# A change to a kernel

A Trainium2 kernel in raw Bass. Each change is traced through the code before it is run; then its result is given, and at the end why.

## The inputs

From the reference program:

~~~python
D_MODEL = 1024
BATCH = 1
SEQ = 256
DEPTH = 2
RET_HEADS = 4
RET_DK = 64
RET_DV = 64
RET_CHUNK = 128
ROPE_BASE = 10000.0
RWKV_HEADS = 6
RWKV_HEAD = 64
RWKV_W = RWKV_HEADS * RWKV_HEAD
DECAY_LORA = 64
AAA_LORA = 64
GATE_LORA = 128
RWKV_GN_EPS = 64e-5
GLA_HEADS = 4
GLA_DK = 48
GLA_DV = 96
GLA_GATE_LORA = 16
GLA_GATE_NORMALIZER = 16.0
GLA_CHUNK = 64
D_MIX = RET_HEADS * RET_DV + RWKV_W + GLA_HEADS * GLA_DV
PEER_HEADS = 8
PEER_NKEYS = 128
PEER_NEXPERTS = PEER_NKEYS * PEER_NKEYS
PEER_QDIM = 256
PEER_QHALF = PEER_QDIM // 2
PEER_TOPK = 16
PEER_BLOCK = 128
NORM_EPS = 1e-6
HEAD_NORM_EPS = 1e-5
RET_SIZES = (RET_HEADS * RET_DK, RET_HEADS * RET_DK, RET_HEADS * RET_DV, RET_HEADS * RET_DV)
RWKV_SIZES = (RWKV_W, RWKV_W, RWKV_W, DECAY_LORA, AAA_LORA, GATE_LORA)
GLA_SIZES = (GLA_HEADS * GLA_DK, GLA_HEADS * GLA_DK, GLA_HEADS * GLA_DV, GLA_GATE_LORA, GLA_HEADS * GLA_DV)
GROUP_SIZES = (sum(RET_SIZES), sum(RWKV_SIZES), sum(GLA_SIZES))
def setup_inputs(seed: int = 0) -> dict:
    key = jax.random.key(seed)
    ks = iter(jax.random.split(key, 32))
    nrm = lambda shape, scale: jax.random.normal(next(ks), shape, jnp.float32) * scale
    L = DEPTH
    return {
        "x": nrm((BATCH, SEQ, D_MODEL), 1.0),
        "norm_mix": 1.0 + nrm((L, D_MODEL), 0.02),
        "norm_ffn": 1.0 + nrm((L, D_MODEL), 0.02),
        "norm_final": 1.0 + nrm((D_MODEL,), 0.02),
        "w_in": nrm((L, D_MODEL, D_IN), D_MODEL ** -0.5),
        "w_out": nrm((L, D_MIX, D_MODEL), D_MIX ** -0.5),
        "rwkv_mu": jax.random.uniform(next(ks), (L, sum(RWKV_SIZES)), jnp.float32),
        "rwkv_w_up": nrm((L, DECAY_LORA, RWKV_W), 0.5 * DECAY_LORA ** -0.5),
        "rwkv_w_bias": jax.random.uniform(next(ks), (L, RWKV_W), jnp.float32, -6.0, 1.0),
        "rwkv_a_up": nrm((L, AAA_LORA, RWKV_W), AAA_LORA ** -0.5),
        "rwkv_a_bias": nrm((L, RWKV_W), 0.5),
        "rwkv_g_up": nrm((L, GATE_LORA, RWKV_W), GATE_LORA ** -0.5),
        "rwkv_k_k": 0.85 + nrm((L, RWKV_W), 0.1),
        "rwkv_k_a": 1.0 + nrm((L, RWKV_W), 0.1),
        "rwkv_r_k": nrm((L, RWKV_HEADS, RWKV_HEAD), 0.1),
        "rwkv_ln_w": 1.0 + nrm((L, RWKV_W), 0.02),
        "rwkv_ln_b": nrm((L, RWKV_W), 0.02),
        "gla_gk_up": nrm((L, GLA_GATE_LORA, GLA_HEADS * GLA_DK), GLA_GATE_LORA ** -0.5),
        "gla_gk_bias": nrm((L, GLA_HEADS * GLA_DK), 0.5),
        "gla_norm_w": 1.0 + nrm((L, GLA_HEADS * GLA_DV), 0.02),
        "peer_w_q": nrm((L, D_MODEL, PEER_HEADS * PEER_QDIM), D_MODEL ** -0.5),
        "peer_sub_keys": nrm((L, PEER_HEADS, 2, PEER_NKEYS, PEER_QHALF), PEER_QHALF ** -0.5),
        "peer_u": nrm((L, PEER_NEXPERTS, D_MODEL), D_MODEL ** -0.5),
        "peer_v": nrm((L, PEER_NEXPERTS, D_MODEL), PEER_TOPK ** -0.5),
    }
def setup_inputs(seed=0):
    import zlib
    import numpy as np
    out = dict(_drawn_inputs(seed))
    spreads = {}
    factors = {'norm_final': 9.046,
     'rwkv_ln_w': 2.903,
     'rwkv_ln_b': 3.049,
     'gla_norm_w': 2.971,
     'norm_ffn': 3.118}
    for name, (base, spread) in spreads.items():
        noise = np.random.default_rng([zlib.crc32(name.encode()), seed]).standard_normal(out[name].shape)
        drawn = base * np.exp(spread * noise) if base else spread * noise
        out[name] = __import__('jax').numpy.asarray(drawn.astype(out[name].dtype))
    for name, factor in factors.items():
        out[name] = (out[name] * factor).astype(out[name].dtype)
    return out
~~~

## The kernel

This version passes the check below. Parts that the changes do not touch are left out, as marked.

~~~python
from contextlib import ExitStack
import numpy as np
import concourse.bass as bass
from concourse import mybir
F32 = mybir.dt.float32
F32R = mybir.dt.float32r
U32 = mybir.dt.uint32
F16 = mybir.dt.float16
I32 = mybir.dt.int32
ALU = mybir.AluOpType
ACT = mybir.ActivationFunctionType
AX = mybir.AxisListType
P = 128
S = 256
# ... lines 15 to 23 left out
N_IN = 15
N_CH = 8
N_OUT = 4
# ... lines 27 to 38 left out
Q_LOAD = N_IN + N_OUT
N_RING = Q_LOAD + PH
SPLIT = [*range(N_IN), *range(Q_LOAD, N_RING)]
# ... lines 42 to 62 left out
def trunk(nc, x_in, w_in, w_out, cols, small, rows, norm_final, w_q, keys, u_t, v_t, const, xconst, out):
    with ExitStack() as ctx:
# ... lines 65 to 67 left out
        def sem(name, per_layer=True):
            s = ctx.enter_context(nc.semaphore(name))
            if per_layer:
                layer_sems.append(s)
            return s
        X = sb("x_res", [P, NT, D])
        HT = sb("h_t", [P, DC, S])
        HTH = sb("h_t_hi", [P, DC, S], F32R)
        HTL = sb("h_t_lo", [P, DC, S], F32R)
        RING = sb("w_ring", [P, 2, 2048])
        EH = sb("expert_hi", [P, 4, 512], F32R)
        EL = sb("expert_lo", [P, 4, 512], F32R)
        AH = sb("act_hi", [P, 2, S], F32R)
        AL = sb("act_lo", [P, 2, S], F32R)
        KONST = sb("const_sb", [P, N_CONST])
        ROWC = sb("row_consts", [P, 2, TOPK])
        COLS = sb("cols_sb", [P, N_COLS])
        IDXQ = sb("idx_quads", [P, S // 4, 8], F16)
        GATET = sb("gate_t", [P, S])
        GATEL = sb("gate_t_lo", [P, S])
        IOTAH = sb("iota_half", [P, P], F16)[:, :]
        HOTX = sb("hot_extra", [P, 1024])
        STAT = sb("stat", [P, 96])
        BIGW = 128 * S
        BIG = sb("big", [P, BIGW])
        PS = ctx.enter_context(nc.psum_tensor("ps", [P, 8, 512], F32))
        ident = KONST[:, K_ID:K_ID + 128]
        iota = KONST[:, K_IOTA:K_IOTA + 128]
        used = [0]
        def big(n):
            a = used[0]
            used[0] += n
            assert used[0] <= BIGW, used[0]
            return BIG[:, a:a + n]
        XC = big(N_XCONST)
        HN = big(NT * D).rearrange("p (t d) -> p t d", t=NT)
        SM = big(N_SMALL)
        ROWS = big(1152)
        RAW = big(2 * 2 * 257).rearrange("p (s b n) -> p s b n", s=2, b=2)
        FM = big(12 * S).rearrange("p (b n) -> p b n", b=12)
        SIGA = big(CT * 2 * S).rearrange("p (c k n) -> p c k n", c=CT, k=2)
        decays = used[0]
        CUM = big(CT * NT * 129).rearrange("p (c k n) -> p c k n", c=CT, k=NT)
        E1 = big(CT * NT * 129).rearrange("p (c k n) -> p c k n", c=CT, k=NT)
        E2 = big(CT * S).rearrange("p (c n) -> p c n", c=CT)
        BTOK = BIG[:, decays:decays + 384]
        KTOK = BIG[:, decays + 384:decays + 768]
        XU = BIG[:, decays + 768:decays + 1536].rearrange("p (a n) -> p a n", a=2)
        STATE = BIG[:, decays + 1536:decays + 1728].rearrange("p (c n) -> p c n", c=CT)
        AR = big(CT * NT * 256).rearrange("p (c k m n) -> p c k m n", c=CT, k=NT, m=2)
        BT = big(CT * S).rearrange("p (c n) -> p c n", c=CT)
        KT = big(CT * S).rearrange("p (c n) -> p c n", c=CT)
        KKN = big(CT * S).rearrange("p (c n) -> p c n", c=CT)
        TMP = big(CT * S).rearrange("p (c n) -> p c n", c=CT)
        MASKED = big(12 * 512).rearrange("p (u m n) -> p u m n", u=12, m=4)
        fm_flat = FM.rearrange("p b n -> p (b n)")
        TI = fm_flat[:, 0:768].rearrange("p (u n) -> p u n", u=12)
        TB = fm_flat[:, 768:1536].rearrange("p (u n) -> p u n", u=12)
        TT = fm_flat[:, 1536:3072].rearrange("p (u n) -> p u n", u=12)
        Y = SIGA.rearrange("p c k n -> p (c k n)")[:, 0:768].rearrange("p (u n) -> p u n", u=12)
        LOWS = XC[:, X_LOW:X_LOW + 768].rearrange("p (n a b) -> p n a b", n=6, a=2)
        UPS = XC[:, X_UP:X_UP + 768].rearrange("p (n a b) -> p n a b", n=6, a=2)
        LOWB, UPF, EYEB = LOWS[:, :, 0, :], UPS[:, :, 0, :], LOWS[:, 1, 1, :]
        UPB = UPF[:, 0]
        VTOK = KKN.rearrange("p c n -> p (c n)").rearrange("p (k n) -> p k n", k=NT)
        GG = RAW.rearrange("p s b n -> p (s b n)")[:, 0:780].rearrange("p (k n) -> p k n", k=NT)
# ... lines 134 to 139 stand in the diff
        mflat = MASKED.rearrange("p u m n -> p (u m n)")
        ROT = mflat[:, 0:1024].rearrange("p (t g h c) -> p t g h c", t=NT, g=8, h=2)
        QKT = mflat[:, 1024:2048].rearrange("p (b n) -> p b n", b=4)
        SCR = mflat[:, 2048:3584].rearrange("p (h n) -> p h n", h=RH)
        RTMP = mflat[:, 3584:4096].rearrange("p (t n) -> p t n", t=NT)
        GE = mflat[:, 4096:5120].rearrange("p (s b n) -> p s b n", s=2, b=2)
        GACC = BIG[:, decays:decays + 1536].rearrange("p (t h n) -> p t h n", t=3, h=GH)
        GAC = BIG[:, decays + 1728:decays + 2240].rearrange("p (t h n) -> p t h n", t=NT, h=GH)
        RSQ = HOTX[:, 0:512].rearrange("p (t n) -> p t n", t=NT)
# ... lines 149 to 154 stand in the diff
        used[0] = SCRATCH * S
        SC = big(NT * 2048).rearrange("p (u n) -> p u n", u=32)
        SC2 = big(2048).rearrange("p (u n) -> p u n", u=16)
        assert used[0] % S == 0
        STAGE1 = used[0] // S
        VAL = big(32 * 16).rearrange("p (u n) -> p u n", u=32)
        IDX = big(32 * 16).rearrange("p (u n) -> p u n", u=32)
        IDXF = big(32 * 16).rearrange("p (u n) -> p u n", u=32)
        CAND = big(16 * NC).rearrange("p (u n) -> p u n", u=16)
        CAND2 = big(16 * NC).rearrange("p (u n) -> p u n", u=16)
        ROWKEY = big(256).rearrange("p (u n) -> p u n", u=16)
        ht_flat = HT[:, :, :].rearrange("p c n -> p (c n)")
        TOPV, POS, PICK, GATE, I1F, I2F, PICKI, COLN = (ht_flat[:, 256 * i:256 * (i + 1)].rearrange("p (u n) -> p u n", u=16) for i in range(8))
        ACTS = BIG[:, :].rearrange("p (e t) -> p e t", t=S)
        HOT = [v.bitcast(F16).rearrange("p (m n) -> p m n", m=16) for v in (ht_flat[:, 0:1024], ht_flat[:, 1024:2048], HOTX[:, :])]
        GATEH = HOTX[:, 0:128].bitcast(F16)
        DECODE = PS[:, 0:4, :].rearrange("p b n -> p (b n)").rearrange("p (m u n) -> p m u n", m=8, u=16)
        DIAG = HOTX[:, 768:1024].rearrange("p (t n) -> p t n", t=NT)
        SQUARES = [HN, BIG[:, 0:NT * D].rearrange("p (t d) -> p t d", t=NT)]
        FROW = BIG[:, 0:D]
        YOUT = BIG[:, D:D + NT * D].rearrange("p (t d) -> p t d", t=NT)
        const_landed = sem("const_landed", False)
        rows_made = sem("rows_made", False)
        x_landed = [sem("x0_landed", False), sem("x1_landed", False)]
# ... lines 179 to 185 stand in the diff
        mixed = sem("mixed")
        zeros_ready = sem("zeros_ready")
        tanh_ready, lora_done, sig_ready = sem("tanh_ready"), sem("lora_done"), sem("sig_ready")
        cum_ready, exp_ready = sem("cum_ready"), sem("exp_ready")
        kksq_ready, kknorm_done, kkmax_ready, kksqrt_ready = sem("kksq_ready"), sem("kknorm_done"), sem("kkmax_ready"), sem("kksqrt_ready")
        kkr_ready, kkb_done, kk_out = sem("kkr_ready"), sem("kkb_done"), sem("kk_out")
        gg_done, gg_out = sem("gg_done"), sem("gg_out")
        rk_ready, ab_ready = sem("rk_ready"), sem("ab_ready")
        vtok_done, vtok_out = sem("vtok_done"), sem("vtok_out")
        unit_done, unit_out = sem("unit_done"), sem("unit_out")
        mrow_done = sem("mrow_done")
        ti_ready, tt_ready = sem("ti_ready"), sem("tt_ready")
        folded, eye_ready, tt_full = sem("folded"), sem("eye_ready"), sem("tt_full")
        y_done, y_out, z_done, z_out = sem("y_done"), sem("y_out"), sem("z_done"), sem("z_out")
        bk_done, bk_out = sem("bk_done"), sem("bk_out")
        chunk_x, chunk_x_out, chunk_u, chunk_u_out = sem("chunk_x"), sem("chunk_x_out"), sem("chunk_u"), sem("chunk_u_out")
        chunk_o, chunk_o_out, state_done, state_out = sem("chunk_o"), sem("chunk_o_out"), sem("state_done"), sem("state_out")
        var_ready, sd_ready = sem("var_ready"), sem("sd_ready")
        rot_ready, rot_done, rot_out = sem("rot_ready"), sem("rot_done"), sem("rot_out")
        score_done, score_out, ret_o, ret_o_out = sem("score_done"), sem("score_out"), sem("ret_o"), sem("ret_o_out")
        gk_done, gk_out, gln_ready = sem("gk_done"), sem("gk_out"), sem("gln_ready")
        gd_ready, ge_ready, gx_ready, gs_done, gs_out = sem("gd_ready"), sem("ge_ready"), sem("gx_ready"), sem("gs_done"), sem("gs_out")
        gla_o, gla_o_out = sem("gla_o"), sem("gla_o_out")
        gacc_zero, gacc_full = sem("gacc_zero"), sem("gacc_full")
        silu_ready, gcum_ready, sq_ready = sem("silu_ready"), sem("gcum_ready"), sem("sq_ready")
        hvar_ready, hsd_ready, hrstd_ready = sem("hvar_ready"), sem("hsd_ready"), sem("hrstd_ready")
        rwkv_affine = sem("rwkv_affine")
        mix_ready, rwkv_ready = sem("mix_ready"), sem("rwkv_ready")
        ot_done, ot_out = sem("ot_done"), sem("ot_out")
        res_done, res_out = sem("res_done"), sem("res_out")
        w_hi, w_lo, w_done = sem("w_hi"), sem("w_lo"), sem("w_done")
        q_out, sc_done, sc_out = sem("q_out"), sem("sc_done"), sem("sc_out")
        passed, arrived = sem("passed"), sem("layer_arrived")
        dve_step, act_step, pool_step = sem("dve_step"), sem("act_step"), sem("pool_step")
        gdiff_ready, gexp_ready, sel_ready, sel_done, sel_out = sem("gdiff_ready"), sem("gexp_ready"), sem("sel_ready"), sem("sel_done"), sem("sel_out")
        uring = [sem("u0_landed"), sem("u1_landed")]
        u_lo_pool = sem("u_lo_pool")
        u_hi, u_lo, u_done, u_act = sem("u_hi"), sem("u_lo"), sem("u_done"), sem("u_act")
        stage1_done, ones_ready, u_mul = sem("stage1_done"), sem("ones_ready"), sem("u_mul")
        hot_eq, hot_gate, quad_done, quad_out = (sem(n) for n in ("hot_eq", "hot_gate", "quad_done", "quad_out"))
        vring = [sem("v0_landed"), sem("v1_landed")]
        v_hi, v_lo, a_hi, a_lo, v_done = sem("v_hi"), sem("v_lo"), sem("a_hi"), sem("a_lo"), sem("v_done")
        v_top, peer_out = sem("v_top"), sem("peer_out")
        final_row, y_ready, y_scaled, stored = (sem(n, False) for n in ("final_row", "y_ready", "y_scaled", "stored"))
        ring_landed = [ring0_landed, ring1_landed]
        def lows_made(i, m):
            return w_lo, 4 * i + m + 1
# ... lines 233 to 239 stand in the diff
            if few:
                return (u_lo, 2 * (j - 1) + D_FEW.index(m) + 1) if m in D_FEW else (u_lo_pool, 8 + 6 * (j - 1) + P_MANY.index(m) + 1)
            if m in D_MANY:
                return u_lo, 2 * (FREE - 1) + 6 * (j - FREE) + D_MANY.index(m) + 1
            return u_lo_pool, 8 + 6 * (FREE - 1) + 2 * (j - FREE) + P_FEW.index(m) + 1
        block = ctx.enter_context(nc.Block())
        early = layer_sems[:layer_sems.index(sc_out) + 1]
        @block.sync
        def _(sp):
            def first_loads(l):
                sp.dma_start(COLS[:, :], cols[l]).then_inc(first_landed, 16)
                sp.dma_start(RING[:, 0, :], w_in[l, 0]).then_inc(first_landed, 16)
            def second_load(l):
                sp.dma_start(RING[:, 1, :], w_in[l, 1]).then_inc(second_landed, 16)
            for t in range(NT):
                sp.dma_start(X[:, t, :], x_in[0, t * P:(t + 1) * P, :]).then_inc(x_landed[t], 16)
            sp.dma_start(KONST[:, :], const).then_inc(const_landed, 16)
            first_loads(0)
            second_load(0)
            sp.sem_inc(go, 1)
            for l in range(L):
                sp.dma_start(XC, xconst).then_inc(params_landed, 16)
                sp.dma_start(SM, small[l]).then_inc(params_landed, 16)
                sp.dma_start(ROWS, rows[l].partition_broadcast(P)).then_inc(params_landed, 16)
                src = ([w_in[l, g] for g in range(N_IN)] + [w_out[l, g] for g in range(N_OUT)]
                       + [w_q[l, g] for g in range(PH)])
                for n in range(2, N_RING):
# ... lines 267 to 272 stand in the diff
                    i = n % 2
                    sp.wait_ge(*freed(n))
                    sp.dma_start(RING[:, i, :], u_t[l, i]).then_inc(uring[i], 16)
                def next_u(j, few):
                    for i in range(2):
                        sp.wait_ge(*u_lows_made(4 * i + 2, j - 1, few))
                        sp.wait_ge(*u_lows_made(4 * i + 3, j - 1, few))
                        sp.dma_start(RING[:, i, :], u_t[l, 2 * j + i]).then_inc(uring[i], 16)
                for i in range(2):
                    sp.wait_ge(u_lo_pool, 4 * i + 4)
                    sp.dma_start(RING[:, i, :], u_t[l, 2 + i]).then_inc(uring[i], 16)
                for j in range(2, FREE + 1):
                    next_u(j, True)
                for j in range(FREE + 1, N_BODY):
                    next_u(j, False)
                sp.wait_ge(passed, 4)
                for s in early:
                    sp.sem_clear(s)
                for i in range(2):
                    sp.wait_ge(*u_lows_made(4 * i + 2, N_BODY - 1, False))
                    sp.wait_ge(*u_lows_made(4 * i + 3, N_BODY - 1, False))
                    sp.dma_start(RING[:, i, :], v_t[l, i]).then_inc(vring[i], 16)
                with sp.Fori(1, 32) as j:
                    for i in range(2):
                        sp.wait_ge(v_lo, 8 * j + 4 * i - 4)
                        sp.dma_start(RING[:, i, :], v_t[l, 2 * j + i]).then_inc(vring[i], 16)
                if l == L - 1:
                    sp.wait_ge(a_lo, 4)
                    sp.dma_start(FROW, norm_final.partition_broadcast(P)).then_inc(final_row, 16)
                else:
                    sp.wait_ge(v_lo, 252)
                    first_loads(l + 1)
                    sp.wait_ge(v_lo, 256)
                    second_load(l + 1)
                    sp.wait_ge(arrived, 4)
                    for s in layer_sems:
                        if s not in early:
                            sp.sem_clear(s)
                    sp.sem_inc(go, 1)
            for t in range(NT):
                sp.wait_ge(y_ready, 2 * t + 2)
                sp.wait_ge(y_scaled, t + 1)
                sp.dma_start(out[0, t * P:(t + 1) * P, :], YOUT[:, t, :]).then_inc(stored, 16)
            sp.wait_ge(stored, 16 * NT)
        @block.tensor
        def _(pe):
            pe.wait_ge(const_landed, 16)
            def turn_h(k):
                for t in range(NT):
                    pe.wait_ge(diag_ready, NT * k + t + 1)
                    for c in range(DC):
                        mm = pe.matmul(PS[:, 4 - 4 * k + c // 2, c % 2 * S + t * P:c % 2 * S + (t + 1) * P], X[:, t, c * P:(c + 1) * P], DIAG[:, t, :],
                                       start=True, stop=True)
                        if t == NT - 1 and c % 2 == 1:
                            mm.then_inc(h_turned, 1)
            def split_products(i, bank, k=None):
                for m in range(4):
                    pe.wait_ge(*lows_made(i, m))
                    w_hi_m = EH[:, m, :].rearrange("p (c n) -> p c n", c=4)
                    w_lo_m = EL[:, m, :].rearrange("p (c n) -> p c n", c=4)
                    o = PS[:, bank, m // 2 * 256:(m // 2 + 1) * 256]
                    for c in range(4):
                        d = 4 * (m % 2) + c
                        if k is not None and m < 2:
                            pe.wait_ge(h_lo, DC * k + d + 1)
# ... lines 338 to 408 left out
            def units():
# ... lines 410 to 423 left out
                pe.wait_ge(proj_out, N_IN)
# ... lines 425 to 448 left out
            def columns_turned():
                pe.wait_ge(unit_out, 12)
                for i, src in enumerate((BT, KT)):
                    for c in range(CT):
                        mm = pe.transpose(PS[:, 4 + i, c * P:(c + 1) * P], src[:, c, 0:P], ident)
                    mm.then_inc(bk_done, 1)
            def invert():
                for n, b in enumerate(LEVELS[1:6]):
                    for k in range(NT):
                        if n == 0 and k == 0:
                            continue
# ... lines 460 to 553 left out
                mm.then_inc(chunk_o, 1)
                out_product(2, 1, 1)
                for f in range(2):
                    out_product(3, 1, f)
            def turn_qk():
                pe.wait_ge(gg_out, 2)
                for t in range(NT):
                    pe.wait_ge(rot_ready, t + 1)
                    for b in range(4):
                        mm = pe.transpose(PS[:, 6 + t, b * P:(b + 1) * P],
                                          ROT[:, t, 2 * b:2 * b + 2, :, :], ident)
                    mm.then_inc(rot_done, 1)
            def scores(b, bank):
                for i in range(2):
                    r = slice(64 * i, 64 * i + 64)
                    pe.matmul(PS[:, bank + i, 0:256], QKT[r, 2 + b, 0:P], QKT[r, b, :], start=True, stop=True)
                    pe.matmul(PS[:, bank + i, 256:384], QKT[r, 2 + b, P:S], QKT[r, b, P:S], start=True, stop=True).then_inc(score_done, 1)
            def retention_outputs():
                pe.wait_ge(score_out, RH)
                pe.wait_ge(proj_out, 11)
                for t in range(NT):
                    for h in range(RH):
                        o = PS[:, 6 + t, h * 64:(h + 1) * 64]
                        v = [ZRET[:, j, 512 + h * 64:512 + (h + 1) * 64] for j in range(NT)]
                        if t == 0:
                            mm = pe.matmul(o, SCR[:, h, 0:P], v[0], start=True, stop=True)
                        else:
                            pe.matmul(o, SCR[:, h, P:256], v[0], start=True, stop=False)
                            mm = pe.matmul(o, SCR[:, h, 256:384], v[1], start=False, stop=True)
                    mm.then_inc(ret_o, 1)
            def level(n, bank):
                if n:
                    pe.wait_ge(gx_ready, n)
                for t in range(NT if n < 8 else 1):
                    for h in range(GH):
                        r, b = slice(64 * (h % 2), 64 * (h % 2) + 64), h // 2
                        at = (2 * t + b) * 64
                        if n < 7:
                            for i in range(2):
                                s = slice(t * P + 64 * i, t * P + 64 * i + 64)
                                lhs, rhs = (GQK[r, 2 + b, s], GQK[r, b, s]) if n == 0 else (GX[r, n % 2, b, s], GX[r, n % 2, b, s])
                                mm = pe.matmul(PS[64 * i:64 * i + 64, bank + h % 2, at:at + 64], lhs, rhs, start=True, stop=True)
                        elif n == 7:
                            mm = pe.matmul(PS[0:64, bank + h % 2, at:at + 64], GX[r, n % 2, b, t * P:t * P + 64], GX[r, n % 2, b, t * P + 64:(t + 1) * P],
                                           start=True, stop=True)
                        else:
                            mm = pe.matmul(PS[:, bank + h % 2, b * P:(b + 1) * P], GX[r, n % 2, b, 0:P], GX[r, n % 2, b, P:S], start=True, stop=True)
                mm.then_inc(gs_done, 1)
            def gla_outputs():
                pe.wait_ge(proj_out, N_IN)
                pe.wait_ge(gacc_full, 3)
                for t in range(NT):
                    for h in range(GH):
                        o = PS[:, 1 + 2 * t, h * GDV:(h + 1) * GDV]
                        v = [ZGLA[:, j, h * GDV:(h + 1) * GDV] for j in range(NT)]
                        if t == 0:
                            mm = pe.matmul(o, GACC[:, 0, h, :], v[0], start=True, stop=True)
                        else:
                            pe.matmul(o, GACC[:, 2, h, :], v[0], start=True, stop=False)
                            mm = pe.matmul(o, GACC[:, 1, h, :], v[1], start=False, stop=True)
                    mm.then_inc(gla_o, 1)
            def turn_out(first, last):
                for t in range(NT):
                    for i, c in enumerate(OUT_CHUNKS[first:last]):
                        mm = pe.transpose(PS[:, 2 * t + i // 4, (i % 4) * P:(i % 4 + 1) * P], HN[:, t, c * P:(c + 1) * P], ident)
                    mm.then_inc(ot_done, 1)
# ... lines 620 to 631 stand in the diff
                    for t in range(NT if i >= 4 else 1):
                        for f in range(2):
# ... lines 634 to 640 stand in the diff
                for t in range(NT):
# ... lines 642 to 653 stand in the diff
                        pe.wait_ge(q_out, g - 3)
                    split_products(N_IN + g, 4 + g % 4, 1 if g == 0 else None)
                pe.wait_ge(keys_landed, 16)
                for t in range(NT):
                    for m in range(4):
                        if t:
                            pe.wait_ge(sc_out, m + 1)
                        pe.wait_ge(q_out, 2 * m + 2 if t == 0 else PH)
                        for i in range(4):
                            b = 4 * m + i
                            mm = pe.matmul(PS[:, m, i * P:(i + 1) * P], QT[:, b, t * P:(t + 1) * P], KEYS[:, b * P:(b + 1) * P],
                                           start=True, stop=True)
                        mm.then_inc(sc_done, 1)
            def turn_sel():
                pe.wait_ge(sel_ready, 1)
                for i, src in enumerate((I1F, I2F, GATE)):
                    for t in range(NT):
                        mm = pe.transpose(PS[:, i, t * P:(t + 1) * P], src[:, t * PH:(t + 1) * PH, :], ident)
                    mm.then_inc(sel_done, 1)
            def u_half(m, j, few):
                e, f = m // 2, m % 2
                first = j is None
                if first:
                    pe.wait_ge(u_lo_pool, m + 1)
                else:
                    pe.wait_ge(*u_lows_made(m, j, few))
                if f == 0:
                    if first and e < 2:
                        if e == 0:
                            pe.wait_ge(sc_out, 8)
                    elif first:
                        pe.wait_ge(u_act, e - 1)
                    else:
                        pe.wait_ge(u_act, 4 * j + e - 1)
                w_hi = EH[:, m % 4, :].rearrange("p (c n) -> p c n", c=4)
                w_lo = EL[:, m % 4, :].rearrange("p (c n) -> p c n", c=4)
                o = PS[:, 4 + e % 2, 0:S]
                for c in range(4):
                    d = 4 * f + c
                    pe.matmul(o, w_hi[:, c, :], HTH[:, d, :], start=d == 0, stop=False)
                    pe.matmul(o, w_hi[:, c, :], HTL[:, d, :], start=False, stop=False)
                    mm = pe.matmul(o, w_lo[:, c, :], HTH[:, d, :], start=False, stop=d == DC - 1)
                mm.then_inc(u_done, 1)
            def quad(i, q):
                pe.wait_ge(hot_gate, q + 1)
                pe.wait_ge(quad_out, q + 1)
                for t in range(4):
                    pe.matmul(PS[:, i, t * P:(t + 1) * P], HOT[i][:, 8 + t, :], HOT[i][:, t, :], start=True, stop=False)
                    mm = pe.matmul(PS[:, i, t * P:(t + 1) * P], HOT[i][:, 12 + t, :], HOT[i][:, t, :], start=False, stop=True)
                mm.then_inc(quad_done, 1)
            def u_and_quads(j, after):
                for m in range(8):
                    u_half(m, j, False)
                    if m in after:
                        i = after.index(m)
                        quad(i, 3 * (j - QB) + i)
            def v_half(m, j, first):
                e, f = m // 2, m % 2
                pe.wait_ge(v_lo, 8 * j + m + 1)
                pe.wait_ge(a_lo, 4 * j + e + 1)
                for t in range(NT):
                    o = PS[:, 2 * t + f, :]
                    a_hi_t, a_lo_t = AH[:, e % 2, t * P:(t + 1) * P], AL[:, e % 2, t * P:(t + 1) * P]
                    start = first and e == 0
                    pe.matmul(o, a_hi_t, EH[:, m % 4, :], start=start, stop=False, skip_group_check=True)
# ... lines 719 to 736 left out
            for l in range(L):
# ... lines 738 to 778 left out
                retention_outputs()
                group(13, 0)
                pe.wait_ge(gs_out, 6)
                level(6, 4)
                group(13, 1)
                pe.wait_ge(gs_out, 7)
                level(7, 4)
                group(14, 0)
                pe.wait_ge(gs_out, 8)
                level(8, 4)
                group(14, 1)
                units()
                invert()
                chunks()
                project_out()
                turn_h(1)
                queries()
                for m in range(8):
                    u_half(m, None, True)
                pe.sem_inc(passed, 1)
                with pe.Fori(1, FREE) as j:
                    for m in range(8):
                        u_half(m, j, True)
                for m in range(4):
                    u_half(m, FREE, False)
                turn_sel()
                for m in range(4, 8):
                    u_half(m, FREE, False)
                with pe.Fori(QB, N_BODY - 1) as j:
                    u_and_quads(j, (1, 4, 6))
                u_and_quads(N_BODY - 1, (1,))
                for m in range(8):
                    v_half(m, 0, True)
                with pe.Fori(1, N_BODY - 1) as j:
                    for m in range(8):
                        v_half(m, j, False)
                for m in range(4):
                    v_half(m, N_BODY - 1, False)
                v_ending()
                if l < L - 1:
                    pe.wait_ge(v_done, 256)
                    pe.sem_inc(arrived, 1)
        @block.scalar
        def _(act):
            steps = [0]
            def link(ins):
                steps[0] += 1
                ins.then_inc(act_step, 1)
                act.wait_ge(act_step, steps[0])
            def squares(k, t, f):
                a = 8 * k + 2 * t + f
                act.activation(SQUARES[k][:, t, f * 512:(f + 1) * 512], X[:, t, f * 512:(f + 1) * 512], ACT.Square, accum_out=STAT[:, a:a + 1]).then_inc(sumsq_ready, 1)
            def root(k, t):
                a = 8 * k + 4 + t
                act.wait_ge(rms_ready, NT * k + t + 1)
                act.activation(STAT[:, a:a + 1], STAT[:, a:a + 1], ACT.Sqrt, scale=1.0 / D).then_inc(rstd_ready, 1)
            def root_table():
                act.activation(STAT[:, 62:63], KONST[:, 0:1], ACT.Sqrt)
            def h_split(col, k):
                for c in range(DC):
                    if c % 2 == 0:
                        act.wait_ge(h_turned, 4 * k + c // 2 + 1)
                    act.activation(HTH[:, c, :], PS[:, 4 - 4 * k + c // 2, c % 2 * S:(c % 2 + 1) * S], ACT.Identity, scale=COLS[:, col + c:col + c + 1]).then_inc(h_hi, 1)
            def landed(i):
                n = SPLIT[i]
                if n == 1:
                    act.wait_ge(second_landed, 16 * l + 16)
                else:
                    act.wait_ge(ring_landed[n % 2], 16 * (n // 2))
            def w_high(i, m):
                act.wait_ge(w_done, 4 * i - 3 + m)
                act.copy(EH[:, m, :], RING[:, SPLIT[i] % 2, m * 512:(m + 1) * 512]).then_inc(w_hi, 1)
            def w_split(i):
                landed(i)
                for m in range(4):
                    w_high(i, m)
            def first_split(m):
                act.copy(EH[:, m, :], RING[:, 0, m * 512:(m + 1) * 512]).then_inc(w_hi, 1)
            def w_split_in(g):
                w_split(g)
            def evac_group(g):
                act.wait_ge(*group_done(g))
                ps = PS[:, g % 4, :].rearrange("p (b n) -> p b n", b=2)
                if g < 6:
                    if g == 0:
                        act.wait_ge(zeros_ready, 1)
                    if g >= 2:
                        act.wait_ge(mixed, g - 1)
                    ins = act.copy(RAW[:, g % 2, :, 1:257], ps)
                elif g == 6:
                    ins = act.mul(GQK[:, 0:2, :], ps, float(GDK) ** -0.5)
                elif g == 7:
                    ins = act.copy(GQK[:, 2:4, :], ps)
                elif g < 12:
                    ins = act.copy(ZRET[:, :, (g - 8) * 256:(g - 7) * 256], ps)
                else:
                    ins = act.copy(ZGLA[:, :, (g - 12) * 256:(g - 11) * 256], ps)
                ins.then_inc(proj_out, 1)
            def u_split(m, j, first):
                if m % 4 == 0:
                    act.wait_ge(uring[m // 4], 16 * (j + 1))
                if first and m < 4:
                    act.wait_ge(w_done, 4 * len(SPLIT) - 3 + m)
                else:
                    act.wait_ge(u_done, 8 * j + m - 3)
                act.copy(EH[:, m % 4, :], RING[:, m // 4, (m % 4) * 512:(m % 4 + 1) * 512]).then_inc(u_hi, 1)
            def u_gelu(e, j):
                act.wait_ge(u_done, 8 * j + 2 * e + 2)
                act.activation(ACTS[:, 4 * j + e, :], PS[:, 4 + e % 2, 0:S], ACT.Gelu).then_inc(u_act, 1)
            def u_gelu_late(e, j):
                act.wait_ge(u_done, 8 * j + 2 * e + 2)
                act.wait_ge(u_mul, 4 * (j - QB) + e + 1)
                act.activation(PS[:, 6 + e % 2, 0:S], PS[:, 4 + e % 2, 0:S], ACT.Gelu).then_inc(u_act, 1)
            def u_pair(e, j):
                for m in (2 * e + 4, 2 * e + 5):
                    u_split(m % 8, j + m // 8, False)
            def u_body(j):
                for e in range(4):
                    u_pair(e, j)
                    u_gelu(e, j)
            def ones(at, n):
                act.activation(ACTS[:, at, :], KONST[:, 0:1].unsqueeze(2).broadcast_to([P, n, S]), ACT.Identity, bias=1.0, scale=0.0).then_inc(ones_ready, 1)
            def gate_rows(i, q, first, last):
                if first == 0:
                    act.wait_ge(hot_eq, q + 1)
                for n in range(first, last):
                    gate = (GATET, GATEL)[n // 4][:, bass.ds(4 * q + n % 4, 1)]
                    ins = act.activation(HOT[i][:, 8 + n, :], HOT[i][:, 4 + n % 4, :], ACT.Identity, scale=gate)
                if last == 8:
                    ins.then_inc(hot_gate, 1)
            def u_and_gates(j, quads, last):
                q = 3 * (j - QB)
                def split(m):
                    if m < 8 or not last:
                        u_split(m % 8, j + m // 8, False)
                    else:
# ... lines 915 to 940 left out
            def v_split(m, j, first):
# ... lines 942 to 947 left out
                act.copy(EH[:, m % 4, :], RING[:, m // 4, (m % 4) * 512:(m % 4 + 1) * 512]).then_inc(v_hi, 1)
# ... lines 949 to 965 left out
            for l in range(L):
# ... lines 967 to 1075 left out
                ins.then_inc(sq_ready, 1)
                act.wait_ge(proj_out, N_IN)
# ... lines 1078 to 1096 left out
                for t in range(NT):
# ... lines 1098 to 1101 left out
                    if t == 0:
                        landed(N_IN)
                    for m in range(2 * t, 2 * t + 2):
                        w_high(N_IN, m)
                h_split(C_FFN, 1)
                w_split(N_IN + 1)
                for g in range(PH):
                    act.wait_ge(*group_done(Q_LOAD + g))
                    act.copy(QT[:, 2 * g:2 * g + 2, :], PS[:, 4 + g % 4, :].rearrange("p (b n) -> p b n", b=2)).then_inc(q_out, 1)
                    if g + 2 < PH:
                        w_split(N_IN + g + 2)
# ... lines 1113 to 1120 left out
                act.sem_inc(passed, 1)
# ... lines 1122 to 1140 left out
                for i in range(3):
                    act.wait_ge(sel_done, i + 1)
                    src = PS[:, i, 0:S]
                    if i < 2:
                        act.copy(pair[:, 1 - i], src.rearrange("p (q t) -> p q t", t=4)).then_inc(sel_out, 1)
                    else:
                        act.copy(IOTAH, iota).then_inc(sel_out, 1)
                        link(act.activation(GATEH, src, ACT.Identity, scale=GATE_SCALE))
# ... lines 1149 to 1171 left out
                for t in range(NT):
# ... lines 1173 to 1176 left out
                    if l == L - 1:
# ... lines 1178 to 1180 left out
                        continue
# ... lines 1182 to 1186 left out
                if l < L - 1:
                    act.sem_inc(arrived, 1)
        @block.vector
        def _(dve):
# ... lines 1191 to 1215 left out
            def w_low(i, m):
                dve.wait_ge(w_hi, 4 * i + m + 1)
                dve.tensor_tensor(EL[:, m, :], RING[:, SPLIT[i] % 2, m * 512:(m + 1) * 512], EH[:, m, :].bitcast(F32), ALU.subtract).then_inc(w_lo, 1)
# ... lines 1219 to 1221 left out
            def mix(g):
# ... lines 1223 to 1232 left out
                dve.sem_inc(mixed, 1)
            def col(n, c):
                return COLS[:, n + c:n + c + 1]
            def scans():
# ... lines 1237 to 1246 left out
                dve.sem_inc(cum_ready, 1)
# ... lines 1248 to 1259 left out
            def bonus():
# ... lines 1261 to 1263 left out
                dve.sem_inc(rk_ready, 1)
            def kk_units():
# ... lines 1266 to 1268 left out
                dve.sem_inc(kk_out, 1)
# ... lines 1270 to 1276 left out
            def columns_of_b():
# ... lines 1278 to 1281 left out
                dve.sem_inc(ab_ready, 1)
            def gla_biases():
# ... lines 1284 to 1287 left out
                dve.sem_inc(gk_out, 1)
# ... lines 1289 to 1295 left out
            def rwkv_units():
# ... lines 1297 to 1330 left out
                for n, b in enumerate(LEVELS[1:]):
                    if n == 1:
                        dve.wait_ge(sq_ready, 1)
# ... lines 1334 to 1366 left out
            def rwkv_out():
# ... lines 1368 to 1380 left out
                dve.sem_inc(var_ready, 1)
# ... lines 1382 to 1390 left out
            def rotate(t):
# ... lines 1392 to 1402 left out
                dve.sem_inc(rot_ready, 1)
# ... lines 1404 to 1442 left out
            def topk():
# ... lines 1444 to 1470 left out
                dve.sem_inc(stage1_done, 1)
# ... lines 1472 to 1502 left out
                dve.sem_inc(gdiff_ready, 1)
# ... lines 1504 to 1511 left out
                def overwrite(dst, i, src):
                    counted(dve.copy_predicated(dst[:, :, :], DECODE[:, i % 7, :, :].bitcast(U32), src.broadcast_to([P, 16, 16])))
# ... lines 1514 to 1539 left out
            def gates():
# ... lines 1541 to 1544 left out
                dve.sem_inc(sel_ready, 1)
            def u_lows(m, j):
                dve.wait_ge(u_hi, 8 * j + m + 1)
                dve.tensor_tensor(EL[:, m % 4, :], RING[:, m // 4, (m % 4) * 512:(m % 4 + 1) * 512], EH[:, m % 4, :].bitcast(F32), ALU.subtract).then_inc(u_lo, 1)
            def v_lows(m, j):
                dve.wait_ge(v_hi, 8 * j + m + 1)
                dve.tensor_tensor(EL[:, m % 4, :], RING[:, m // 4, (m % 4) * 512:(m % 4 + 1) * 512], EH[:, m % 4, :].bitcast(F32), ALU.subtract).then_inc(v_lo, 1)
# ... lines 1552 to 1606 left out
            for l in range(L):
# ... lines 1608 to 1656 left out
                dve.sem_inc(rwkv_ready, 1)
                for t in range(NT):
                    for f in range(2):
                        dve.wait_ge(res_done, 4 + 2 * t + f)
                        xs = X[:, t, f * 512:(f + 1) * 512]
                        dve.tensor_tensor(xs, xs, PS[:, 4 + 2 * t + f, :], ALU.add).then_inc(res_out, 1)
                        if t == 1:
                            w_low(N_IN, f)
                    scaled_diagonal(1, t)
                for m in range(2, 4):
                    w_low(N_IN, m)
                h_lows(C_FFN, 1)
                for i in range(N_IN + 1, len(SPLIT)):
                    w_lows(i)
                topk()
                dve.sem_inc(passed, 1)
# ... lines 1673 to 1676 left out
                dve.sem_inc(u_mul, 2)
                dve.sem_inc(quad_out, 3)
# ... lines 1679 to 1716 left out
                if l < L - 1:
                    for m in range(2, 4):
                        w_low(0, m)
                    dve.sem_inc(arrived, 1)
        @block.gpsimd
        def _(pool):
            pool.wait_ge(const_landed, 16)
            def u_lows(m, j):
                pool.wait_ge(u_hi, 8 * j + m + 1)
                pool.tensor_tensor(EL[:, m % 4, :], RING[:, m // 4, (m % 4) * 512:(m % 4 + 1) * 512], EH[:, m % 4, :].bitcast(F32), ALU.subtract).then_inc(u_lo_pool, 1)
# ... lines 1727 to 1739 left out
            def level_operand(n):
# ... lines 1741 to 1746 left out
                pool.sem_inc(gx_ready, 1)
# ... lines 1748 to 1755 left out
            for l in range(L):
# ... lines 1757 to 1762 left out
                pool.sem_inc(folded, 1)
# ... lines 1764 to 1775 left out
                pool.sem_inc(mix_ready, 1)
# ... lines 1777 to 1779 left out
                pool.sem_inc(mix_ready, 1)
# ... lines 1781 to 1789 left out
                pool.sem_inc(rwkv_affine, 1)
                for m in range(8):
                    u_lows(m, 0)
                pool.sem_inc(passed, 1)
# ... lines 1794 to 1803 left out
                if l < L - 1:
                    pool.sem_inc(arrived, 1)
# ... lines 1806 to 1883 left out
~~~

## The check

Each version is built for the chip and then run in the instruction-level simulator with its race detector on. The run must end, and the outputs must be finite and agree with the reference within bounds. A version can fail by a data race, a semaphore race, a deadlock, NaN or inf, wrong values, a read of memory that it has not written, or a refusal by the build. The simulator fills memory that was never written with NaN and refuses most reads of bytes that still belong to an earlier tile. The race detector takes semaphore waits and drains, with what follows from them, as order. Queue order serves between TensorE's matmuls and transposes, except in the row-tile case below; on another engine it does not order a compute instruction's write after an earlier compute instruction's read, whatever the distance. It also counts as data races, when nothing orders them, two engines on one PSUM bank and 32-partition quadrant, reads included; two matmuls from different row tiles of one tiling mode into one bank and quadrant; and two Pool instructions in which different Q7 cores both read or both write the same 16 partitions, the cores being counted from each operand's start partition. A wait on an engine's compute instruction covers its earlier compute instructions. Most reads of SBUF or PSUM bytes last written under another tensor's name are refused, padding included.

## Change 1, to the kernel above

~~~diff
--- before.py
+++ after.py
@@ -134,6 +134,7 @@
         ZRET = big(NT * 1024).rearrange("p (t n) -> p t n", t=NT)
         ZGLA = big(NT * 768).rearrange("p (t n) -> p t n", t=NT)
         GBIAS = ZRET[:, :, 0:384]
+        outw_at = used[0]
         GQK = big(4 * S).rearrange("p (b n) -> p b n", b=4)
         GB = big(2 * S).rearrange("p (b n) -> p b n", b=2)
         GX = big(2 * 2 * S).rearrange("p (s b n) -> p s b n", s=2, b=2)
@@ -149,6 +150,7 @@
         GSQ = GX.rearrange("p s b n -> p (s b n)")[:, 0:768].rearrange("p (t n) -> p t n", t=NT)
         XB = TT.rearrange("p u n -> p (u n)")[:, 0:768].rearrange("p (k n) -> p k n", k=NT)
         OT = HT
+        OUTW = BIG[:, outw_at:outw_at + 2048]
         used[0] = 0
         QT = big(16 * S).rearrange("p (b n) -> p b n", b=16)
         KEYS = BIG[:, 4096:6144]
@@ -179,7 +181,7 @@
         go = sem("layer_go", False)
         first_landed, second_landed = sem("first_landed", False), sem("second_landed", False)
         params_landed, ring0_landed, ring1_landed = sem("params_landed"), sem("ring0_landed"), sem("ring1_landed")
-        ring_free, keys_landed = sem("ring_free"), sem("keys_landed")
+        keys_landed = sem("keys_landed")
         sumsq_ready, rms_ready, rstd_ready, rstd_turned = sem("sumsq_ready"), sem("rms_ready"), sem("rstd_ready"), sem("rstd_turned")
         diag_ready, h_turned, h_hi, h_lo = sem("diag_ready"), sem("h_turned"), sem("h_hi"), sem("h_lo")
         proj_out = sem("proj_out")
@@ -233,7 +235,7 @@
         def freed(n):
             if n in SPLIT:
                 return lows_made(SPLIT.index(n), 3)
-            return ring_free, n - N_IN + 1
+            return res_done, (1, 2, 3, 7)[n - N_IN]
         def group_done(n):
             return w_done, 4 * SPLIT.index(n) + 4
         def u_lows_made(m, j, few):
@@ -267,6 +269,10 @@
                     if n == Q_LOAD:
                         sp.wait_ge(ot_done, 2 * NT)
                         sp.dma_start(KEYS, keys[l]).then_inc(keys_landed, 16)
+                    if n == N_IN + 2:
+                        sp.wait_ge(sq_ready, 1)
+                        sp.dma_start(OUTW, src[n]).then_inc(ring_landed[n % 2], 16)
+                        continue
                     sp.wait_ge(*freed(n - 2))
                     sp.dma_start(RING[:, n % 2, :], src[n]).then_inc(ring_landed[n % 2], 16)
                 for n in (N_RING - 2, N_RING - 1):
@@ -620,12 +626,9 @@
             def out_product(i, t, f):
                 n = N_IN + i // 2
                 pe.wait_ge(ring_landed[n % 2], 16 * (n // 2))
-                w = RING[:, n % 2, :].rearrange("p (c n) -> p c n", c=2)
+                w = (OUTW if n == N_IN + 2 else RING[:, n % 2, :]).rearrange("p (c n) -> p c n", c=2)
                 return pe.matmul(PS[:, 4 + 2 * t + f, :], OT[:, i, t * P:(t + 1) * P], w[:, i % 2, f * 512:(f + 1) * 512],
                                  start=i == 0, stop=i == DC - 1, skip_group_check=True)
-            def out_group_used(g):
-                pe.wait_ge(res_done, g + 1)
-                pe.sem_inc(ring_free, 1)
             def project_out():
                 pe.wait_ge(chunk_o_out, 2)
                 for i in range(N_EARLY):
@@ -634,7 +637,6 @@
                             mm = out_product(i, t, f)
                     if i in (1, 3):
                         mm.then_inc(res_done, 1)
-                        out_group_used(i // 2)
                 pe.wait_ge(rwkv_ready, 1)
                 turn_out(N_EARLY, DC)
                 pe.wait_ge(ot_out, 4)
@@ -642,12 +644,10 @@
                     for f in range(2):
                         mm = out_product(5, t, f)
                 mm.then_inc(res_done, 1)
-                out_group_used(2)
                 for t in range(NT):
                     for f in range(2):
                         out_product(6, t, f)
                         out_product(7, t, f).then_inc(res_done, 1)
-                out_group_used(6)
             def queries():
                 for g in range(PH):
                     if g >= 4:
~~~

### Trace

1. The hunks, in order.
- Line 137: `outw_at = used[0]` marks the column of BIG where GQK begins.
- Line 153: `OUTW = BIG[:, outw_at:outw_at + 2048]`, a view with no allocation.
- Line 182: the semaphore `ring_free` goes.
- Line 238: `freed(n)` for n = 15..18 returns `res_done` with 1, 2, 3, 7.
- Line 272: load n = 17 waits `sq_ready` >= 1, writes OUTW, increments `ring_landed[1]`, and skips the `freed(15)` wait.
- Line 629: `out_product` reads OUTW when n is 17.
- Lines 631 to 653: `out_group_used` and its calls go.

2. Operand and space. OUTW is fp32 in SBUF, as RING is, with 2048 columns viewed as `"p (c n) -> p c n", c=2`, so each slice is 512 columns wide. The moving operand is legal for fp32 and one bank. GQK is 4*256 = 1024 columns, GB 512 and GX 1024, 2560 in all, so OUTW ends inside GX. No bytes are added.

3. The new `freed` values. `res_done` is incremented by matmuls: i = 1 gives 1, i = 3 gives 2, product 5 gives 3, and the four products 7 give 4 to 7. DVE's `res_done, 4 + 2 * t + f` agrees. Group g uses products 2g and 2g+1, so the counts 1, 2, 3, 7 close groups 15, 16, 17, 18. The i = 0..3 products for t = 1 are issued in `chunks` ahead of `project_out`; the Trainium skill's page on TensorE says matmuls start and complete in program order, so a later matmul's increment covers them. Removing the trailing PE waits and `ring_free` therefore loses no order for the ring.

4. Ring slots after the skip. n = 15 is in slot 1 and n = 16 in slot 0. n = 18 waits `freed(16)`, `res_done` 2, then overwrites slot 0. n = 19 waits `freed(17)`, `res_done` 3, and overwrites slot 1, last used by n = 15, which was finished at 1. n = 20 waits `freed(18)`, 7. Each overwrite follows its last reader.

5. Does the new wait make a cycle? SP blocks at n = 17 until ScalarE signals `sq_ready`. By then loads up to 16 have been issued, so all input groups can be split. The squares need retention and GLA outputs, which use groups up to 14, and no load beyond 16. n = 18 follows after `res_done` 2, from products on loads 15 and 16. No instruction needed for `sq_ready` needs load 17, so no cycle shows in the printed lines.

6. What lives under OUTW? Offsets from `outw_at`: GQK 0..1023, GB 1024..1535, GX 1536..2559. OUTW is 0..2047, so it covers GQK, GB and the first 512 columns of flat GX. The unchanged line `GSQ = GX.rearrange("p s b n -> p (s b n)")[:, 0:768]` puts GSQ at 1536..2303. The overlap of OUTW with GSQ is 1536..2047: all 384 columns of t = 0 and 128 of t = 1.

7. Are the old GLA operands dead at `sq_ready`? GQK and GX feed the `level` matmuls, whose results feed GACC, and `gla_outputs` waits `gacc_full`. If the squares are of the GLA outputs, as GSQ's size 2*4*96 = 768 says, ScalarE reaches `sq_ready` only after `gla_o`. GQK and the GX level operands are then finished. GB's readers are left out, though they precede the gates that build the levels. That part gives no fault on the printed lines.

8. Is GSQ itself dead at `sq_ready`? The signal is `ins.then_inc(sq_ready, 1)` on ScalarE, and the consumer is DVE: `if n == 1: dve.wait_ge(sq_ready, 1)` within the unit inversion. The name, the width of GSQ and RSQ (full [2, 384] and [2, 256], one square per element) and the later `hvar_ready` fit squares that ScalarE writes and DVE then sums per head. The writing lines and any reducing lines are left out; a per-head accumulator output with GSQ as a discarded result would be an escape. Under the fitting reading, `sq_ready` marks the moment GSQ becomes readable, and DVE's reads come after it.

9. Does anything put the DMA after those reads? SP's lines before it are `sp.wait_ge(sq_ready, 1)` and `sp.dma_start(OUTW, src[n])`. Earlier SP waits are on `w_lo` for groups up to 14; DVE's split of group 14 comes before `rwkv_units`, since `group(14, 1)` precedes `units()` and `invert()` on PE. No SP wait names a DVE increment made after the reduction. DVE and SP are released by the same increment, and the DMA writes columns 1536..2047 while DVE may read them. This is an unordered write against a read on SBUF. Real timing could keep the values right, but the detector counts only waits and drains, with what follows from them.

10. The landing count of load 17. Slot 1 loads 3, 5, ..., 15 take `ring_landed[1]` to 16*7 = 112, and load 17 takes it to 128. PE's wait for n = 15 is `16 * (n // 2)` = 112. Before, load 17 waited for `res_done` 1, which follows PE's wait for load 15. Now it waits for `sq_ready` alone. Is load 15 known to have landed? Its first user is an `out_product`, whose OT comes from normalised heads, after the squares. ScalarE's `landed` uses SPLIT, which omits 15. So in the printed lines both DMAs can be in flight on one semaphore, and 112 can be met by a mixture of their increments. The Trainium skill's DMA page warns of exactly this: with two DMAs in flight sharing a semaphore, the later one's early engine completions can fill the count. This is a second fault, of the semaphore kind.

11. Later life of OUTW. PE's last read is product 5, closed by `res_done` 3. QT and KEYS occupy columns 0..6143 of BIG, while `outw_at` is past 25000 from the printed sizes alone, so they do not meet. ACTS rows that high are written in the expert phase, behind DVE's residual and the queries. No fault there.

12. Ranking. Both faults follow `sq_ready`. The OUTW write meets the GSQ reads as data moves; the ring count is at issue when load 17 increments and when PE waits for 112 in the later `chunks` stage. The data access is thus likely to be reported first, though it rests on an unseen reduction. The semaphore race is the runner-up and needs no unseen line except that none waits for load 15 earlier. The forecast is a data race between the OUTW load and the reads of GSQ.

Verdict before the run: it fails with a data race (chance of passing: 9 in 100).

### Result

The version failed with a semaphore race.

~~~text
SemaphoreRace: PE (I-2442) waits for semaphore $109 ring1_landed >= 112, which can be met by SP (I-89) (incremented it to 112) and also by SP (I-93) (incremented it to 128): on hardware the wait may pass after either.
~~~

## Trying a fix

Step 10 found this: I-89 is load 15, reaching 112 on `ring1_landed`; I-93 is load 17, reaching 128; I-2442 is PE's wait for 112. SP must see 112 before issuing load 17. Step 9's likely GSQ race, same start, needs early `ot_done` too.

~~~diff
--- before.py
+++ after.py
@@ -272,4 +272,6 @@
                     if n == N_IN + 2:
                         sp.wait_ge(sq_ready, 1)
+                        sp.wait_ge(ot_done, NT)
+                        sp.wait_ge(ring_landed[n % 2], 16 * (n // 2 - 1))
                         sp.dma_start(OUTW, src[n]).then_inc(ring_landed[n % 2], 16)
                         continue
~~~

For n = 17 the second wait is for 112, so load 17's increments follow all those PE counts. `ot_done` 2 likely marks the early transposes of normalised HN, after DVE's reads of GSQ, and needs no load 17, so no cycle is expected. The total stays 128, and no space is added. The remaining risk is a left-out access to GB, GX or GSQ after those transposes, or a different order of the early `turn_out`. Chance of passing: 85 in 100.

The patched version passed the check.

The run shows that the fault is gone with both waits added. SP's wait for 112 is the one that puts load 17's increment after the counted ones. The patched version was not run on a chip. "SP must see 112" is too strong: a semaphore of its own for load 17 would do too. The `ot_done` wait guesses at left-out lines, was not tested alone and is more order than the reported fault needs.

## Why change 1 failed

With two DMAs on one semaphore, a wait for at least a count is safe against an increment it did not count only if that increment is ordered after the wait or after the counted ones. Before the change, `ring_free`, raised by PE behind its wait for load 15, supplied that order. By the Trainium skill's DMA page a chip could be harmed: PE could read stale weights. How far the two loads overlap in time is not run.

The trace in hindsight. Step 10 had the right numbers, including the mixture of increments; step 12 went wrong. It ranked that fault "runner-up" behind a race that steps 8 and 9 rested on a reduction by DVE, inferred from names and sizes. The printed waits and increments already supported the semaphore race better.

No run reports the race on `GSQ`. The patched version orders load 17 behind `ot_done` as well, so its pass does not tell whether that race was there.

Step 10 also misnamed the old protection: load 17 waited for `ring_free` 1, raised by PE after `res_done` 1, not for `res_done` itself. Step 4 checked slot reuse, which is sound but is not the landing count.

To carry over. When a DMA is moved to a new buffer and loses its buffer-free wait, check whether that wait also kept two transfers on one completion semaphore apart. Rank a fault proved from printed lines above one inferred from names.
